# A change to a kernel

A Trainium2 kernel in raw Bass. Each change is traced through the code before it is run; then its result is given, and at the end why.

## The inputs

From the reference program:

~~~python
D_MODEL = 1024
BATCH = 1
SEQ = 256
DEPTH = 1
N_BRANCH = 4
BRANCH_WIDTH = 512
EPS = 1e-6
Q_BLOCK = 128
GM_GROUPS = 4
GM_CHUNK = 128
GM_GROUP_DIM = BRANCH_WIDTH // GM_GROUPS
DSA_HEADS = 4
DSA_HEAD_DIM = BRANCH_WIDTH // DSA_HEADS
DSA_LATENT = 128
IDX_HEADS = 4
IDX_DIM = 64
TOPK_MAX = 256
CONV_WIDTH = 3
FOX_HEADS = 4
FOX_HEAD_DIM = BRANCH_WIDTH // FOX_HEADS
W = BRANCH_WIDTH
IN_SPLITS = (
    W, W, W,
    W, DSA_LATENT, IDX_HEADS * IDX_DIM, IDX_DIM, IDX_HEADS, W,
    W, W, W, W,
    W, W, W, FOX_HEADS, W,
    N_BRANCH * D_MODEL,
)
IN_WIDTH = sum(IN_SPLITS)
N_META = 16
CHUNK = 64
META_PAD = (-N_META) % CHUNK
N_FGROUPS = 4
FGROUP_DIM = 128
F_WIDTH = N_FGROUPS * FGROUP_DIM
N_HEADS = 8
HEAD_DK = 128
HEAD_DV = 128
QK_WIDTH = N_HEADS * HEAD_DK
V_WIDTH = N_HEADS * HEAD_DV
QKV_WIDTH = 2 * QK_WIDTH + V_WIDTH
CONV_K = 5
SPLIT_SIZES = (F_WIDTH, QKV_WIDTH, V_WIDTH, 4 * N_HEADS, D_MODEL, D_MODEL)
IN_WIDTH_2 = sum(SPLIT_SIZES)
N_GROUPS = 8
def setup_inputs(seed=0):
    out = dict(first_inputs(seed))
    for name, value in second_inputs(seed + 1).items():
        if name != "x":
            out[name + "_2"] = value
    return out
def setup_inputs(seed=0):
    import zlib
    import numpy as np
    out = dict(_drawn_inputs(seed))
    spreads = {}
    factors = {'gm_ln_g': 3.941,
     'gm_ln_b': 8.0,
     'dsa_kv_g': 5.136,
     'fox_b_f': 2.703,
     'out_norm_g_2': 3.178,
     'b_router_group_2': 7.25,
     'b_router_expert_2': 7.294}
    for name, (base, spread) in spreads.items():
        noise = np.random.default_rng([zlib.crc32(name.encode()), seed]).standard_normal(out[name].shape)
        drawn = base * np.exp(spread * noise) if base else spread * noise
        out[name] = jnp.asarray(drawn.astype(out[name].dtype))
    for name, factor in factors.items():
        out[name] = (out[name] * factor).astype(out[name].dtype)
    return out
~~~

## The kernel

This version passes the check below. Parts that the changes do not touch are left out, as marked.

~~~python
from contextlib import ExitStack
import numpy as np
import concourse.bass as bass
from concourse import mybir
D = 1024
SEQ = 256
P = 128
KD = D // P
TT = SEQ // P
META = 16
LEN = SEQ + META
W1 = 512
# ... lines 13 to 16 left out
EPS = 1e-6
# ... lines 18 to 20 left out
SLOTS = 4
BLOCK = 4096
# ... lines 23 to 27 left out
COLS, _at = {}, 0
for _n, _w in (("norm_g", KD), ("final_g", KD), ("conv_w", 3 * CW), ("kv_g", 1), ("b_f", 1), ("norm1_g", KD),
               ("norm2_g", KD), ("last_g", KD), ("conv5", 5 * 24), ("out_g", 1)):
    COLS[_n] = (_at, _at + _w)
    _at += _w
N_COLS = _at
# ... lines 34 to 40 left out
        self.b, self.n, self.bank, self.order = b, n, bank, order
# ... lines 42 to 51 left out
def build(nc, A):
# ... lines 53 to 55 left out
    with ctx:
        sems = {}
        def sem(name):
            if name not in sems:
                sems[name] = ctx.enter_context(nc.semaphore(name))
            return sems[name]
        RING, ARENA = SLOTS * BLOCK, 36824
        with nc.sbuf_tensor("weights", [P, RING], f32) as weights, nc.sbuf_tensor("arena", [P, ARENA], f32) as arena:
# ... lines 64 to 70 left out
        def rounded(at, cols):
            assert at % 8 == 0
            name = f"{at}_{cols}"
            with nc.sbuf_tensor(f"below_{name}", [P, at], f32), nc.sbuf_tensor(f"rounded_{name}", [P, cols], f32r) as x:
                pass
            return x[:, :]
# ... lines 77 to 83 left out
        res = place(KD * LEN).rearrange("p (k t) -> p k t", k=KD)
        cols = place(N_COLS)
        consts_at = top[0]
        ident = place(P)
        ones = place(P)
# ... lines 89 to 91 left out
        tri = place(4 * P)
        top[0] = layer_base = -(-top[0] // 8) * 8
        def col(name, j=0):
            a = COLS[name][0]
            return cols[:, a + j:a + j + 1]
        stat_at = [0]
        def stat(n):
            a = stat_at[0]
            stat_at[0] += n
            assert stat_at[0] <= 256
            return stats[:, a:a + n]
        banks = [ctx.enter_context(nc.psum_tensor(f"bank{b}", [P, 512], f32)) for b in range(8)]
        full = [sem(f"bank{b}_full") for b in range(8)]
        free = [sem(f"bank{b}_free") for b in range(8)]
        fills, uses, turn, readers = {}, [0] * 8, {}, {}
        def fill(name, pool, block=None):
# ... lines 108 to 111 left out
            if block is not None:
                readers[block] = fills[name]
        def quarter(q):
            return slice(q % 2 * QUARTER, (q % 2 + 1) * QUARTER)
        WHOLE_SLOT = (0, 1, 0, 1, 0, 1, 0, 1, 2, 3, 0, 1)
        def whole_in(i):
# ... lines 118 to 123 stand in the diff
        GATE = {n: 14 + 3 * i for i, n in enumerate(ORDER)}
        WB = {n: 16 + 3 * i for i, n in enumerate(ORDER)}
        WO = 26
        FIN, K0, K1, V0, V1, GF, WF, Q0, Q1, ZB, GD, WD, WO2 = 28, 29, 30, 31, 32, 33, 35, 36, 37, 38, 40, 42, 44
# ... lines 128 to 132 left out
        h1_hi, h1_hi_r = chunked(both(KD * SEQ), KD)
# ... lines 134 to 154 left out
        gates_at = top[0]
# ... lines 156 to 170 left out
        rms = g_(SEQ)
        rstd1, warm = stat(TT), olat.rearrange("p h t -> p (h t)")[:, 0:512]
# ... lines 173 to 175 left out
        merged, merged_lo_r = chunked(both(KD * SEQ), KD)
        top[0] = layer_base
        hn, hn_hi_r = chunked(both(KD * LEN), KD)
# ... lines 179 to 186 left out
        hn_lo, hn_lo_r = chunked(both(KD * LEN), KD)
# ... lines 188 to 204 left out
        w_ab, w_ab_lo_r = chunked(both(KD * 32), KD)
        w_ab_hi, w_ab_hi_r = chunked(both(KD * 32), KD)
        rms2 = place(LEN)
# ... lines 208 to 215 left out
        f_T = f_T_f.rearrange("p (g t) -> p g t", g=4)
# ... lines 217 to 239 left out
        o_rn = [arena[:, zone + i * SEQ:zone + (i + 1) * SEQ] for i in range(2)]
        row_of = stat(7)
# ... lines 242 to 248 stand in the diff
        KEYS_AT = {key: i + 1 for i, key in enumerate("f00 f01 b10 b11 f10 f11".split())}
        VALUES_AT = {key: i + 1 for i, key in enumerate("b00 b01 f00 f01 b10 b11 f10 f11".split())}
        LE, GE = 0, 1
        amask = lambda m: tri[:, m * P:(m + 1) * P]
# ... lines 253 to 258 left out
        def four_of(bank, n=P, rows=P, heads=4):
# ... lines 260 to 299 left out
        r_rms, r_exp2, spare = stat(TT), stat(TT), stat(2)
# ... lines 301 to 317 left out
        def two(bank):
            return bank[:, :].rearrange("p (j t) -> p j t", j=2)
        @block.tensor
        def _(pe):
            def begin(name, pool=WK, block=None):
                fill(name, pool, block)
                f = fills[name]
                if f.n > 0:
                    pe.wait_ge(free[f.b], f.n)
                return f
            def end(f, last):
                last.then_inc(full[f.b], 1)
# ... lines 330 to 337 left out
            def project_T(names, b, x, n, stride=W1, kk=KD, per=2, pool=PJ, ready=None, column=0):
                cols, had = stride // 2, None
                for i, name in enumerate(names):
                    half, at = divmod(column + i * per * P, cols)
                    if half != had:
                        w, had = halved(b, half), half
                    f = begin(name, pool, 2 * b + half)
                    for j in range(per):
                        for k in range(kk):
                            if ready and i == j == 0:
                                signal, value = ready(k)
                                pe.wait_ge(sem(signal), value)
                            c = k * cols + at + j * P
                            last = matmul3(f.bank[:, j * n:(j + 1) * n], [m[:, c:c + P] for m in w],
                                           [m[:, k, :] for m in x], k == 0, k == kk - 1)
                    end(f, last)
# ... lines 354 to 364 left out
            def column_sums(name, src, n, done=0):
                f = begin(name)
                for k in range(KD):
                    pe.wait_ge(sem("squares"), done + k // 2 + 1)
                    last = nc.tensor.matmul(f.bank[:, 0:n], ones, src[:, k, :], start=k == 0, stop=k == KD - 1)
                end(f, last)
            def warm_up(bank, n):
                for _ in range(n):
                    nc.tensor.matmul(bank[:, :], warm[:, 0:P], warm, start=True, stop=True)
            def token_sums(name, src):
                f = begin(name)
                for t in range(TT):
                    for j in range(KD // 2):
                        if t == 0:
                            pe.wait_ge(sem("sq_pairs"), j + 2)
# ... lines 380 to 387 stand in the diff
                end(f, last)
            sq = h1_lo
            pe.wait_ge(sem("sq_pairs"), 1)
# ... lines 391 to 399 stand in the diff
            rows_of = lambda k, t=0, n=SEQ: [m[:, k, t * P:t * P + n] for m in h1]
            ff_, fk, fc = begin("f", WK, 0), begin("ki", PJ, 0), begin("c", WK, 0)
            last = {}
            for k in range(KD):
                pe.wait_ge(sem("normed"), k + 1)
# ... lines 405 to 519 left out
            for n in ORDER:
                for half in range(2):
                    project_T([f"g{n}{2 * half + j}" for j in range(2)], GATE[n] + half, h1, SEQ)
                pe.wait_ge(sem(f"y{n}"), 2)
# ... lines 524 to 537 stand in the diff
                    last = matmul3(f.bank[0:n, t * 32:(t + 1) * 32], [m[:, k, a:a + n] for m in hn_all],
                                   (w_ab_hi_r[:, k, :], w_ab_lo_r[:, k, :]), k == 0, k == KD - 1)
            end(f, last)
            project_T([f"k{h}" for h in range(4)], K0, hn_all, LEN, per=1)
            for g in range(4):
                pe.wait_ge(sem("f_T"), g + 1)
# ... lines 544 to 595 left out
            def to_tokens(kind, half, src, ready):
                pe.wait_ge(sem(f"{kind}_done"), ready)
# ... lines 598 to 911 left out
            def router_part(j):
                pe.wait_ge(sem("h2"), 2 * j + 2)
                for t, f in enumerate(logits_of):
                    for k in (2 * j, 2 * j + 1):
                        last = nc.tensor.matmul(f.bank[:, 0:72], m_T[:, k, t * P:(t + 1) * P], w_router[:, k, :],
                                                start=k == 0, stop=k == KD - 1)
# ... lines 918 to 924 stand in the diff
                                                start=k == 0, stop=k == KD - 1)
# ... lines 926 to 956 left out
            with pe.Fori(0, count) as p:
                with pe.Fori(0, N_GROUPS // 2) as pair:
                  for u in range(2):
# ... lines 960 to 976 left out
                    if u == 1:
                        pe.wait_ge(sem("odd_in"), 64 * (p * (N_GROUPS // 2) + pair) + 64)
# ... lines 979 to 998 left out
                    for i, b in enumerate((0, 1, 2, 7)):
                        for j in range(2):
                            c = (2 * i + j) * P
                            last = nc.tensor.matmul(banks[b][:, j * SEQ:(j + 1) * SEQ], yb[:, c:c + P], pick_T, start=True, stop=True)
                        last.then_inc(sem("scattered"), 1)
                read_count(pe, count)
# ... lines 1005 to 1015 stand in the diff
            last.then_inc(sem("ssq5"), 1)
        @block.scalar
        def _(act):
            halves = [0]
            def lead(n):
                for _ in range(n):
# ... lines 1022 to 1026 left out
                    for q in (2 * h, 2 * h + 1):
                        act.wait_ge(sem(f"slot{q % RAW}_in"), 16 * (q // RAW + 1))
                        nc.scalar.activation(w_hi[h % SPLIT][:, quarter(q)], raw[q % RAW], ACT.Copy).then_inc(sem("w_hi"), 1)
            def lead_for(name):
                while halves[0] < N_HALVES and readers[halves[0] - SPLIT].order < fills[name].order:
                    lead(1)
            def got(name):
                f = fills[name]
                lead_for(name)
                act.wait_ge(full[f.b], f.n + 1)
                return f
            chain = [0]
            def link(ins):
                chain[0] += 1
                ins.then_inc(sem("act_chain"), 1)
                act.wait_ge(sem("act_chain"), chain[0])
# ... lines 1043 to 1047 left out
            def quarter_hi(q):
                act.wait_ge(sem(f"slot{q % RAW}_in"), 16 * (q // RAW + 1))
                nc.scalar.activation(w_hi[q // 2][:, quarter(q)], raw[q % RAW], ACT.Copy).then_inc(sem("w_hi"), 1)
            def norm_hi(j):
                act.wait_ge(sem("h_rows"), j + 1)
                nc.scalar.activation(h1_hi_r[:, 2 * j:2 * j + 2, :], two(banks[H_BANKS[j]]), ACT.Copy).then_inc(sem("h_hi"), 1)
            sq = h1_lo
            act.wait_ge(sem("sq_pairs"), 1)
            nc.scalar.activation(nmax["f"][:, 0:1], warm[:, 0:1], ACT.Sqrt)
# ... lines 1057 to 1062 stand in the diff
            norm_hi(0)
            quarter_hi(2)
            norm_hi(1)
# ... lines 1066 to 1072 stand in the diff
                last = nc.scalar.activation(gates[:, t, 0:P], f.bank[:, t * SEQ:t * SEQ + P], ACT.Square,
                                            accum_out=css[:, t:t + 1])
            last.then_inc(sem("css"), 1)
            f = got("f")
# ... lines 1077 to 1083 stand in the diff
            link(nc.scalar.activation(ff[0:NH, 1, :], ff[0:NH, 1, :], ACT.Exp, scale=-1.0))
            nc.scalar.activation(ff[0:NH, 1, :], ff[0:NH, 1, :], ACT.Ln, bias=1.0).then_inc(sem("ln_f"), 1)
            evacuate("dq0", dq[:, 0:2, :], "dq", scale=P ** -0.5)
            evacuate("dq1", dq[:, 2:4, :], "dq", scale=P ** -0.5)
            for n, (t, odd) in enumerate(((0, 0), (0, 1), (1, 0), (1, 1))):
                f = got(f"dots{n}")
                dst = (relu0, relu1)[t][:, odd::2, :]
# ... lines 1091 to 1103 left out
            def exps(a, ts=range(TT)):
                for t in ts:
# ... lines 1106 to 1108 left out
                                                    bias=nmax[a][:, t * NH + h:t * NH + h + 1],
                                                    accum_out=psum[a][:, t * NH + h:t * NH + h + 1])
# ... lines 1111 to 1117 stand in the diff
            evacuate("dz0", y[3][:, 0:2, :], "dz", func=ACT.Silu)
# ... lines 1119 to 1128 left out
            for i, n in enumerate(ORDER):
                for j in range(4):
                    if i > 0:
                        lead_for(f"br{ORDER[i - 1]}{j}")
# ... lines 1133 to 1155 stand in the diff
            for p, t in regions:
                link(nc.scalar.activation(gx[p, t], gl[p, t], ACT.Abs))
                link(nc.scalar.activation(gx[p, t], gx[p, t], ACT.Exp, scale=-1.0))
# ... lines 1159 to 1188 left out
            def tokens(kind, half):
                dst, small = (k_tok, k_meta) if kind == "k" else (v_tok, v_meta)
# ... lines 1191 to 1247 left out
            def late_values(l):
                act.wait_ge(sem("new_v"), VALUES_AT[l.key])
                for i, h in enumerate(l.hs):
                    last = nc.scalar.activation(late_v[l.n][:, i, :], new_v[l.n][:, i, :], ACT.Copy,
                                                scale=krem[:, l.tile, l.j + h:l.j + h + 1])
# ... lines 1253 to 1346 left out
            for j in range(4):
                act.wait_ge(sem("h2"), 2 * j + 1)
                nc.scalar.activation(o_sq[:, 2 * j:2 * j + 2, :], res[:, 2 * j:2 * j + 2, META:], ACT.Square).then_inc(sem("squares"), 1)
            nc.scalar.activation(spare[:, 0:1], ones[:, 0:1], ACT.Sqrt)
            act.wait_ge(sem("variance"), 6)
            nc.scalar.activation(r_rms, r_rms, ACT.Sqrt).then_inc(sem("deviation"), 1)
# ... lines 1353 to 1369 left out
            with act.Fori(0, count) as p:
                with act.Fori(0, N_GROUPS // 2) as pair:
                  for u in range(2):
# ... lines 1373 to 1375 left out
                    nc.scalar.activation(xg[:, 0:4, :].rearrange("p k s -> p (k s)"), banks[0][:, :], ACT.Copy).then_inc(sem("xg"), 1)
                    act.wait_ge(sem("gate_up"), it + 1)
                    act.wait_ge(sem("hid"), it + 1)
                    nc.scalar.activation(act_g, banks[3][:, 0:FE], ACT.Silu).then_inc(sem("silu"), 1)
                    act.wait_ge(sem("hid_turned"), it + 1)
                    nc.scalar.activation(hid_T.rearrange("p f s -> p (f s)"), banks[4][:, 0:2 * P], ACT.Copy).then_inc(sem("hid_T"), 1)
                    act.wait_ge(sem("down"), 2 * it + 3)
                    nc.scalar.activation(yb[:, 0:512], banks[5][:, :], ACT.Copy).then_inc(sem("yb"), 1)
                read_count(act, count)
            for j in range(4):
                act.wait_ge(sem("moe_done"), 1)
                nc.scalar.activation(o_sq5[:, 2 * j:2 * j + 2, :], res[:, 2 * j:2 * j + 2, META:], ACT.Square).then_inc(sem("squares"), 1)
# ... lines 1388 to 1394 stand in the diff
            def got(name):
                f = fills[name]
                dve.wait_ge(full[f.b], f.n + 1)
                return f
            chain = [0]
            def link(ins):
                chain[0] += 1
                ins.then_inc(sem("dve_chain"), 1)
                dve.wait_ge(sem("dve_chain"), chain[0])
# ... lines 1404 to 1409 left out
            sq = h1_lo
            def rms_rows(name, i, n):
                f = got(name)
                nc.vector.tensor_scalar(rms[:, 0:n], f.bank[:, 0:n], 1.0 / D, EPS, ALU.mult, ALU.add).then_inc(sem("variance"), 1)
                dve.wait_ge(sem("deviation"), i)
                link(nc.vector.reciprocal(rms[:, 0:n], rms[:, 0:n]))
                dve.sem_inc(free[f.b], 1)
            def split(x, hi, lo):
                link(nc.vector.tensor_copy(hi, x))
                link(nc.vector.tensor_tensor(lo, x, hi.bitcast(f32), ALU.subtract))
            def split_y(n, i):
                js = slice(2 * i, 2 * i + 2)
                split(y[n][:, js], y_hi[n][:, js], y_lo[n][:, js])
            nc.vector.memset(warm, 0.0).then_inc(sem("sq_pairs"), 1)
            for j in range(KD // 2):
                dve.wait_ge(sem("squares"), j + 1)
                nc.vector.tensor_tensor(sq[:, 2 * j, :], sq[:, 2 * j, :], sq[:, 2 * j + 1, :], ALU.add).then_inc(sem("sq_pairs"), 1)
            sums = got("ssq1")
            nc.vector.tensor_scalar(rstd1, sums.bank[:, 0:TT], 1.0 / D, EPS, ALU.mult, ALU.add).then_inc(sem("variance"), 1)
            dve.wait_ge(sem("deviation"), 1)
            nc.vector.reciprocal(rstd1, rstd1).then_inc(sem("rstd"), 1)
            dve.wait_ge(sem("cols_in"), 16)
            dve.wait_ge(sem("res_in"), 16)
            row_bank = got("rms_rows")
            def norm_rows(j):
# ... lines 1435 to 1437 left out
                last.then_inc(sem("h_rows"), 1)
            def norm_lo(j):
                dve.wait_ge(sem("h_hi"), j + 1)
                pair = slice(2 * j, 2 * j + 2)
                nc.vector.tensor_tensor(h1_lo_r[:, pair, :], two(banks[H_BANKS[j]]), h1_hi_r[:, pair, :].bitcast(f32),
                                        ALU.subtract).then_inc(sem("normed"), 2)
            norm_rows(0)
            norm_rows(1)
            for j in range(KD // 2):
                norm_lo(j)
# ... lines 1448 to 1455 stand in the diff
            dve.sem_inc(sem("variance"), 1)
# ... lines 1457 to 1463 stand in the diff
                dve.sem_inc(sem("cn"), 1)
# ... lines 1465 to 1527 left out
            for t in range(TT):
# ... lines 1529 to 1531 left out
                link(nc.vector.tensor_scalar(av[:, t, :], f.bank[:, :], mv[:, 2 * t:2 * t + 1], None, ALU.subtract))
                dve.sem_inc(free[f.b], 1)
# ... lines 1534 to 1540 stand in the diff
                nc.vector.tensor_tensor(av[:, t, :], av[:, t, :], ln_rows[:, W1:], ALU.add).then_inc(sem("av"), 1)
            evacuate("au0", cpad[:, 0:2, 0:SEQ])
# ... lines 1543 to 1592 left out
            for i, n in enumerate(ORDER):
                for j in range(4):
                    f = got(f"br{n}{j}")
                    dve.wait_ge(sem("gate"), 4 * i + j + 1)
                    m = merged[:, 2 * j:2 * j + 2, :]
# ... lines 1598 to 1632 stand in the diff
            ab = f.bank[:, 0:96].rearrange("p (t j) -> p t j", t=3)
# ... lines 1634 to 1964 left out
            sums = [got(f"ssq4{t}") for t in range(TT)]
            for t in range(TT):
                last = nc.vector.tensor_scalar(r_rms[:, t:t + 1], sums[t].bank[:, 0:1], 1.0 / D, EPS, ALU.mult, ALU.add)
            last.then_inc(sem("variance"), 1)
            dve.wait_ge(sem("deviation"), 6)
# ... lines 1970 to 2035 left out
            with dve.Fori(0, count) as p:
                with dve.Fori(0, N_GROUPS // 2) as pair:
                  for u in range(2):
# ... lines 2039 to 2052 left out
                    nc.vector.tensor_copy(xg[:, 4:8, :].rearrange("p k s -> p (k s)"), banks[1][:, :]).then_inc(sem("xg"), 1)
                    dve.wait_ge(sem("gathered"), 3 * it + 3)
                    nc.vector.tensor_copy(pick_T, banks[2][:, 0:SEQ]).then_inc(sem("pick_T"), 1)
                    dve.wait_ge(sem("silu"), it + 1)
                    nc.vector.tensor_tensor(hid, act_g, banks[3][:, FE:2 * FE], ALU.mult).then_inc(sem("hid"), 1)
                    dve.wait_ge(sem("down"), 2 * it + 4)
                    nc.vector.tensor_copy(yb[:, 512:D], banks[6][:, :]).then_inc(sem("yb"), 1)
                    for i, b in enumerate((0, 1, 2, 7)):
                        dve.wait_ge(sem("scattered"), 4 * it + i + 1)
                        x = res[:, 2 * i:2 * i + 2, META:]
                        nc.vector.tensor_tensor(x, x, two(banks[b]), ALU.add).then_inc(sem("added"), 1)
                read_count(dve, count)
                nc.vector.tensor_scalar(code, code, -float(CAP), None, ALU.add).then_inc(sem("code"), 1)
# ... lines 2066 to 2072 stand in the diff
            nc.vector.tensor_scalar(rstd5, banks[3][:, 0:TT], 1.0 / D, EPS, ALU.mult, ALU.add).then_inc(sem("variance"), 1)
            dve.wait_ge(sem("deviation"), 7)
            nc.vector.reciprocal(rstd5, rstd5).then_inc(sem("rstd"), 1)
            dve.wait_ge(sem("ssq5"), 2)
            for k in range(KD):
                nc.vector.scalar_tensor_tensor(out_T[:, k, :], res[:, k, META:], col("last_g", k), banks[4][:, 0:SEQ], ALU.mult,
                                               ALU.mult).then_inc(sem("final"), 1)
        @block.gpsimd
        def _(pool):
            def trail(hs):
                for q in range(2 * hs.start, 2 * hs.stop):
                    pool.wait_ge(sem("w_hi"), q + 1)
                    hi, lo = w_hi[q // 2 % SPLIT][:, quarter(q)], w_lo[q // 2 % SPLIT][:, quarter(q)]
                    nc.gpsimd.tensor_tensor(lo, raw[q % RAW], hi.bitcast(f32), ALU.subtract).then_inc(sem("w_lo"), 1)
# ... lines 2087 to 2103 left out
            for i, lanes, src in ((2, slice(0, 16), y1), (3, slice(0, 16), y1), (0, slice(16, 32), y2), (1, slice(16, 32), y2),
                                (3, slice(16, 32), y2)):
                nc.gpsimd.tensor_copy(system[q[i], lanes, q[i]], src[q[i], lanes, :]).then_inc(sem("blocks_p"), 1)
# ... lines 2107 to 2124 left out
        def _(sp):
            sp.dma_start(res, A["hcatT"]).then_inc(sem("res_in"), 16)
            sp.dma_start(arena[:, consts_at:consts_at + 4 * P], A["consts"]).then_inc(sem("consts_in"), 16)
            sp.dma_start(cols, A["cols"]).then_inc(sem("cols_in"), 16)
            for h in range(N_HALVES):
# ... lines 2130 to 2133 left out
                if h == 4:
# ... lines 2135 to 2137 left out
                    sp.dma_start(wuk, A["wuk"]).then_inc(sem("small_in"), 16)
                    sp.dma_start(wuv, A["wuv"]).then_inc(sem("small_in"), 16)
# ... lines 2140 to 2146 stand in the diff
                    sp.dma_start(tri[:, 0:4 * P], A["tri"]).then_inc(sem("second_in"), 16)
                    sp.dma_start(level_mask, A["level"]).then_inc(sem("second_in"), 16)
# ... lines 2149 to 2158 left out
            def load_gate_up(q, u, js=range(PER)):
                for j in js:
                    name = "odd_in" if u else f"slot{WHOLE_SLOT[N_BLOCKS - ZB + j]}_in"
                    src = A["gate_up"][q, j] if isinstance(q, int) else A["gate_up"][bass.ds(q, 1), j].rearrange("o p c -> (o p) c")
                    sp.dma_start(gate_up[u][j], src).then_inc(sem(name), 16)
            def load_down(q):
                for j in range(2):
                    src = A["down"][q, j] if isinstance(q, int) else A["down"][bass.ds(q, 1), j].rearrange("o p c -> (o p) c")
                    sp.dma_start(down[j], src).then_inc(sem("down_in"), 16)
# ... lines 2168 to 2197 left out
            with sp.Fori(1, n_passes * (N_GROUPS // 2) - 1) as pair:
                refill(pair)
# ... lines 2200 to 2206 stand in the diff
    f32 = np.float32
# ... lines 2208 to 2231 left out
def lay_out(I):
# ... lines 2233 to 2249 left out
    cols = [chunks(a) for a in (I["norm_g"], I["final_g"], I["conv_w"], I["dsa_kv_g"])] + [b_f]
# ... lines 2251 to 2281 left out
    got = result.results[0]["o"]
    return np.ascontiguousarray(got.transpose(2, 1, 0).reshape(1, SEQ, D))
~~~

## The check

Each version is built for the chip and then run in the instruction-level simulator with its race detector on. The run must end, and the outputs must be finite and agree with the reference within bounds. A version can fail by a data race, a semaphore race, a deadlock, NaN or inf, wrong values, a read of memory that it has not written, or a refusal by the build. The simulator fills memory that was never written with NaN and refuses most reads of bytes that still belong to an earlier tile. The race detector takes semaphore waits and drains, with what follows from them, as order. Queue order serves between TensorE's matmuls and transposes, except in the row-tile case below; on another engine it does not order a compute instruction's write after an earlier compute instruction's read, whatever the distance. It also counts as data races, when nothing orders them, two engines on one PSUM bank and 32-partition quadrant, reads included; two matmuls from different row tiles of one tiling mode into one bank and quadrant; and two Pool instructions in which different Q7 cores both read or both write the same 16 partitions, the cores being counted from each operand's start partition. A wait on an engine's compute instruction covers its earlier compute instructions. Most reads of SBUF or PSUM bytes last written under another tensor's name are refused, padding included.

## Change 1, to the kernel above

~~~diff
--- before.py
+++ after.py
@@ -118,6 +118,7 @@
             return 16 * (2 * N_HALVES // RAW + WHOLE_SLOT[:i + 1].count(WHOLE_SLOT[i]))
         PJ, WK = (0, 1, 2), (3, 4, 5, 6, 7)
         H_BANKS = (7, 1, 6, 3)
+        SQ_BANKS, HN_BANKS = (5, 6), (5, 6)
         ROWS_IN, KEYS_IN = (3, 4), (5, 6)
         INDEX, BQ, DQ, DK, DV, AV, AU, AZ, DZ, BZ, CB, CC, CX, CZ = range(14)
         ORDER = (0, 3, 2, 1)
@@ -242,7 +243,13 @@
         z_g, g_g = (ring[3][:, i * 2048:(i + 1) * 2048].rearrange("p (j k t) -> p j k t", j=4, k=2) for i in range(2))
         Z_AT = 1
         QUERIES_AT = 0
-        sq_all = arena[:, layer_base + 3 * KD * LEN:layer_base + 4 * KD * LEN].rearrange("p (k t) -> p k t", k=KD)
+        RAW_AT = layer_base + 2 * KD * LEN
+        raw_hi_r, raw_lo_r = (rounded(RING + RAW_AT + i * KD * LEN, KD * LEN).rearrange("p (k t) -> p k t", k=KD) for i in range(2))
+        sum_x, sum_g = (arena[:, RAW_AT + 2 * KD * LEN + i * 512:RAW_AT + 2 * KD * LEN + (i + 1) * 512] for i in range(2))
+        both_g, factors2 = stat(KD), stat(2 * TT)
+        meta_n = tri[:, 0:KD * META].rearrange("p (k t) -> p k t", k=KD)
+        meta_sq = arena[:, gates_at + 1024:gates_at + 1024 + KD * META].rearrange("p (k t) -> p k t", k=KD)
+        meta_var = stat(META)
         UNITS = [(1, 0), (2, 0), (1, 1), (2, 1)]
         STEPS = [[Lane(d, step, half) for half in range(2) for d in "fb"] for step in range(2)]
         META_LEVELS = 4
@@ -380,8 +387,7 @@
                         last = nc.tensor.matmul(f.bank[:, t:t + 1], src[:, 2 * j, t * P:(t + 1) * P], ones[:, 0:1],
                                                 start=j == 0, stop=j == KD // 2 - 1)
                 end(f, last)
-            def token_rows(name, column, pool=WK):
-                f = begin(name, pool)
+            def token_rows(f, column):
                 for t in range(TT):
                     last = nc.tensor.matmul(f.bank[:, t * P:(t + 1) * P], column[:, t:t + 1].to_broadcast([P, P]), ident,
                                             start=True, stop=True)
@@ -391,9 +397,12 @@
             warm_up(banks[5], 4)
             pe.wait_ge(sem("consts_in"), 16)
             token_sums("ssq1", sq)
-            warm_up(banks[5], 1)
+            f = begin("rms_rows", (2,))
+            pe.wait_ge(sem("squares"), 5)
+            for k in range(KD):
+                nc.tensor.matmul(f.bank[:, SEQ:SEQ + META], ones, meta_sq[:, k, :], start=k == 0, stop=k == KD - 1)
             pe.wait_ge(sem("rstd"), 1)
-            token_rows("rms_rows", rstd1, (2,))
+            token_rows(f, rstd1)
             warm_up(banks[5], 2)
             w = w_hi[0], w_lo[0]
             part = lambda x, c, n: [m[:, c:c + n] for m in x]
@@ -524,14 +533,29 @@
                 project_T([f"br{n}{j}" for j in range(4)], WB[n], (y_hi[n], y_lo[n]), SEQ, stride=D, kk=CW)
             for half in range(2):
                 project_T([f"wo{2 * half + j}" for j in range(2)], WO + half, (h1_hi_r, merged_lo_r), SEQ,
-                          ready=lambda k: ("merged", 4 * 3 + k // 2 + 1))
-            column_sums("ssq2", sq, SEQ, 4)
-            column_sums("ssq3", sq_all, LEN, 8)
+                          ready=lambda k: ("merged", 4 * 3 + 2 * (k // 2) + 2))
             hn_all = hn_hi_r, hn_lo_r
             hn_x = [m[:, :, META:] for m in hn_all]
-            project_T([f"fin{g}" for g in range(4)], FIN, hn_all, LEN, per=1, ready=lambda k: ("normed", KD + k + 1))
+            def fourier_in(g):
+                project_T([f"fin{g}"], FIN, (raw_hi_r, raw_lo_r), LEN, per=1, column=g * P,
+                          ready=(lambda k: ("normed", KD + k + 1)) if g == 0 else None)
+            fourier_in(0)
+            f = begin("sums")
+            for s, src in enumerate((sum_g, sum_x)):
+                pe.wait_ge(sem("sq_pairs"), 12 + s)
+                for t in range(TT):
+                    for i in range(2):
+                        last = nc.tensor.matmul(f.bank[:, 2 * s + t:2 * s + t + 1], src[:, i * SEQ + t * P:i * SEQ + (t + 1) * P],
+                                                ones[:, 0:1], start=i == 0, stop=i == 1)
+            end(f, last)
+            fourier_in(1)
+            pe.wait_ge(sem("rstd"), 2)
+            token_rows(begin("rows12"), factors2[:, 0:TT])
+            token_rows(begin("rows1", (7,)), factors2[:, TT:])
+            fourier_in(2)
+            fourier_in(3)
             pe.wait_ge(sem("second_in"), 16 * 5)
-            pe.wait_ge(sem("normed"), 2 * KD + 1)
+            pe.wait_ge(sem("normed"), 3 * KD + 1)
             f = begin("ab")
             for t, (a, n) in enumerate(((0, META), (META, P), (META + P, P))):
                 for k in range(KD):
@@ -918,7 +942,7 @@
                     if j == 3:
                         end(f, last)
             def sums_part(j):
-                pe.wait_ge(sem("squares"), 12 + j + 1)
+                pe.wait_ge(sem("squares"), 13 + j + 1)
                 for t, f in enumerate(sums_of):
                     for k in (2 * j, 2 * j + 1):
                         last = nc.tensor.matmul(f.bank[:, 0:1], o_sq[:, k, t * P:(t + 1) * P], ones[:, 0:1],
@@ -1005,11 +1029,11 @@
             for t in range(TT):
                 for j in range(KD // 2):
                     if t == 0:
-                        pe.wait_ge(sem("sq_pairs"), 5 + j + 1)
+                        pe.wait_ge(sem("sq_pairs"), 13 + j + 1)
                     last = nc.tensor.matmul(banks[3][:, t:t + 1], o_sq5[:, 2 * j, t * P:(t + 1) * P], ones[:, 0:1],
                                             start=j == 0, stop=j == KD // 2 - 1)
             last.then_inc(sem("ssq5"), 1)
-            pe.wait_ge(sem("rstd"), 2)
+            pe.wait_ge(sem("rstd"), 3)
             for t in range(TT):
                 last = nc.tensor.matmul(banks[4][:, t * P:(t + 1) * P], rstd5[:, t:t + 1].to_broadcast([P, P]), ident,
                                         start=True, stop=True)
@@ -1057,6 +1081,7 @@
             act.wait_ge(sem("res_in"), 16)
             for j in range(4):
                 nc.scalar.activation(sq[:, 2 * j:2 * j + 2, :], res[:, 2 * j:2 * j + 2, META:], ACT.Square).then_inc(sem("squares"), 1)
+            nc.scalar.activation(meta_sq, res[:, :, 0:META], ACT.Square).then_inc(sem("squares"), 1)
             for q in (0, 1): quarter_hi(q)
             act.wait_ge(sem("variance"), 1)
             nc.scalar.activation(rstd1, rstd1, ACT.Sqrt).then_inc(sem("deviation"), 1)
@@ -1066,7 +1091,10 @@
             norm_hi(2)
             quarter_hi(3)
             norm_hi(3)
-            for q in (4, 5): quarter_hi(q)
+            quarter_hi(4)
+            act.wait_ge(sem("variance"), 2)
+            nc.scalar.activation(meta_var, meta_var, ACT.Sqrt).then_inc(sem("deviation"), 1)
+            quarter_hi(5)
             halves[0] = SPLIT
             f = got("c")
             for t in range(TT):
@@ -1077,7 +1105,7 @@
             act.wait_ge(sem("cols_in"), 16)
             link(nc.scalar.activation(ff[0:NH, 0, :], f.bank[0:NH, 0:SEQ], ACT.Identity, bias=col("b_f")[0:NH]))
             act.sem_inc(free[f.b], 1)
-            act.wait_ge(sem("variance"), 2)
+            act.wait_ge(sem("variance"), 3)
             nc.scalar.activation(css, css, ACT.Sqrt).then_inc(sem("deviation"), 1)
             evacuate("qi", qi, "qiki")
             link(nc.scalar.activation(ff[0:NH, 1, :], ff[0:NH, 0, :], ACT.Abs))
@@ -1111,7 +1139,7 @@
                     last.then_inc(sem("soft_exp"), 1)
             exps("f")
             lead_for("av1")
-            act.wait_ge(sem("variance"), 3)
+            act.wait_ge(sem("variance"), 4)
             nc.scalar.activation(lnsd, lnsd, ACT.Sqrt).then_inc(sem("deviation"), 1)
             evacuate("az0", y[0][:, 0:2, :], "az", func=ACT.Silu)
             evacuate("az1", y[0][:, 2:4, :], "az", func=ACT.Silu)
@@ -1133,23 +1161,43 @@
                         act.wait_ge(sem("merged"), 4 * (i - 1) + j + 1)
                     evacuate(f"g{n}{j}", gates[:, 2 * j:2 * j + 2, :], "gate", func=ACT.Sigmoid)
             for j in range(4):
+                lead_for(f"br{ORDER[3]}{j}")
+                act.wait_ge(sem("merged"), 4 * 3 + 2 * j + 1)
+                nc.scalar.activation(h1_hi_r[:, 2 * j:2 * j + 2, :], two(fills[f"br{ORDER[3]}{j}"].bank),
+                                     ACT.Copy).then_inc(sem("h_hi"), 1)
+            for j in range(4):
                 lead_for(f"wo{j}")
                 act.wait_ge(sem("x1"), j + 1)
-                nc.scalar.activation(sq[:, 2 * j:2 * j + 2, :], res[:, 2 * j:2 * j + 2, META:], ACT.Square).then_inc(sem("squares"), 1)
-            lead_for("ssq2")
-            act.wait_ge(sem("variance"), 4)
-            nc.scalar.activation(rms, rms, ACT.Sqrt).then_inc(sem("deviation"), 1)
+                x1 = two(fills[f"wo{j}"].bank)
+                if j == 0:
+                    link(nc.scalar.activation(raw_hi_r[:, :, 0:META], meta_n, ACT.Copy))
+                pair = res[:, 2 * j:2 * j + 2, META:]
+                link(nc.scalar.activation(pair, x1, ACT.Copy))
+                for i, k in enumerate((2 * j, 2 * j + 1)):
+                    last = nc.scalar.activation(raw_hi_r[:, k, META:], x1[:, i, :], ACT.Copy, scale=both_g[:, k:k + 1])
+                last.then_inc(sem("h_hi"), 1)
+                if j > 0:
+                    act.wait_ge(sem("sq_pairs"), 5 + 2 * j)
+                of_g, of_x = (two(banks[b]) for b in SQ_BANKS)
+                for i, k in enumerate((2 * j, 2 * j + 1)):
+                    last = nc.scalar.activation(of_g[:, i, :], pair[:, i, :], ACT.Square, scale=col("final_g", k))
+                last.then_inc(sem("squares"), 1)
+                nc.scalar.activation(of_x, pair, ACT.Square).then_inc(sem("squares"), 1)
+            lead_for("fin0")
+            nc.scalar.activation(spare[:, 0:1], ones[:, 0:1], ACT.Sqrt)
+            lead_for("sums")
+            f = fills["sums"]
+            act.wait_ge(sem("variance"), 5)
+            nc.scalar.activation(f.bank[:, 8:8 + 2 * TT], factors2, ACT.Sqrt).then_inc(sem("deviation"), 1)
+            for part_hi, part_raw in ((hn_hi_r, raw_hi_r), (hn_lo_r, raw_lo_r)):
+                nc.scalar.activation(part_hi[:, :, 0:META], part_raw[:, :, 0:META].bitcast(f32), ACT.Copy)
+            lead_for("fin2")
             for j in range(4):
-                act.wait_ge(sem("final"), 2 * j + 2)
-                nc.scalar.activation(sq_all[:, 2 * j:2 * j + 2, :], res[:, 2 * j:2 * j + 2, :], ACT.Square).then_inc(sem("squares"), 1)
-            lead_for("ssq3")
-            act.wait_ge(sem("variance"), 5)
-            nc.scalar.activation(rms2, rms2, ACT.Sqrt).then_inc(sem("deviation"), 1)
-            for g in range(4):
-                f = got(f"fin{g}")
-                link(nc.scalar.activation(f_T[:, g, :], f.bank[:, 0:LEN], ACT.Copy))
-                act.sem_inc(free[f.b], 1)
-                act.sem_inc(sem("f_T"), 1)
+                act.wait_ge(sem("h_rows"), 4 + j + 1)
+                nc.scalar.activation(hn_hi_r[:, 2 * j:2 * j + 2, META:], two(banks[HN_BANKS[j % 2]]), ACT.Copy).then_inc(sem("h_hi"), 1)
+            lead_for("fin3")
+            act.wait_ge(sem("second_in"), 16 * 5)
+            nc.scalar.activation(w_ab_hi_r, w_ab, ACT.Copy).then_inc(sem("h_hi"), 1)
             regions = ((slice(0, META), slice(0, 1)), (slice(0, P), slice(1, 3)))
             lead_for("ab")
             act.wait_ge(sem("ab"), 1)
@@ -1388,7 +1436,7 @@
             act.wait_ge(sem("variance"), 7)
             nc.scalar.activation(rstd5, rstd5, ACT.Sqrt).then_inc(sem("deviation"), 1)
             for i in (1, 3):
-                act.wait_ge(sem("final"), KD + 2 * i + 2)
+                act.wait_ge(sem("final"), 2 * i + 2)
                 act.dma_start(A["o"][:, 2 * i:2 * i + 2, :], out_T[:, 2 * i:2 * i + 2, :]).then_inc(sem("out"), 16)
         @block.vector
         def _(dve):
@@ -1448,8 +1496,19 @@
                 if j + 2 < KD // 2:
                     norm_rows(j + 2)
             dve.wait_ge(sem("normed"), KD)
+            dve.sem_inc(free[sums.b], 1)
+            nc.vector.tensor_scalar(meta_var, row_bank.bank[:, SEQ:SEQ + META], 1.0 / D, EPS, ALU.mult,
+                                    ALU.add).then_inc(sem("variance"), 1)
+            link(nc.vector.tensor_tensor(both_g, cols[:, COLS["final_g"][0]:COLS["final_g"][1]],
+                                         cols[:, COLS["norm1_g"][0]:COLS["norm1_g"][1]], ALU.mult))
+            dve.wait_ge(sem("deviation"), 2)
+            meta_row = row_bank.bank[:, SEQ + META:SEQ + 2 * META]
+            link(nc.vector.reciprocal(meta_row, meta_var))
+            for k in range(KD):
+                last = nc.vector.scalar_tensor_tensor(meta_n[:, k, :], res[:, k, 0:META], col("norm1_g", k), meta_row,
+                                                      ALU.mult, ALU.mult)
+            link(last)
             dve.sem_inc(free[row_bank.b], 1)
-            dve.sem_inc(free[sums.b], 1)
             f = got("c")
             dve.wait_ge(sem("css"), 1)
             link(nc.vector.tensor_scalar(css, css, 1.0 / P, EPS, ALU.mult, ALU.add))
@@ -1457,7 +1516,7 @@
             for t in range(TT):
                 nc.vector.tensor_scalar(wi[:, t * NH:(t + 1) * NH], f.bank[:, t * SEQ + P:t * SEQ + P + NH],
                                         NH ** -0.5 * IDX ** -0.5, None, ALU.mult)
-            dve.wait_ge(sem("deviation"), 2)
+            dve.wait_ge(sem("deviation"), 3)
             link(nc.vector.reciprocal(css, css))
             for t in range(TT):
                 link(nc.vector.tensor_scalar(cn[:, t, :], f.bank[:, t * SEQ:t * SEQ + P], css[:, t:t + 1], None, ALU.mult))
@@ -1534,7 +1593,7 @@
                 link(nc.vector.tensor_scalar(lnsd[:, t:t + 1], mv[:, 2 * t + 1:2 * t + 2], EPS, None, ALU.add))
             softmax_out("f")
             dve.sem_inc(sem("variance"), 1)
-            dve.wait_ge(sem("deviation"), 3)
+            dve.wait_ge(sem("deviation"), 4)
             link(nc.vector.reciprocal(lnsd, lnsd))
             for t in range(TT):
                 link(nc.vector.scalar_tensor_tensor(av[:, t, :], av[:, t, :], lnsd[:, t:t + 1], ln_rows[:, 0:W1], ALU.mult, ALU.mult))
@@ -1598,35 +1657,94 @@
                     g = gates[:, 2 * j:2 * j + 2, :]
                     if i == 0:
                         link(nc.vector.tensor_tensor(m, two(f.bank), g, ALU.mult))
-                    else:
-                        link(nc.vector.tensor_tensor(g, two(f.bank), g, ALU.mult))
-                        link(nc.vector.tensor_tensor(m, m, g, ALU.add))
+                        dve.sem_inc(free[f.b], 1)
+                        dve.sem_inc(sem("merged"), 1)
+                        continue
+                    link(nc.vector.tensor_tensor(two(f.bank), two(f.bank), g, ALU.mult))
+                    if i < 3:
+                        link(nc.vector.tensor_tensor(m, two(f.bank), m, ALU.add))
+                        dve.sem_inc(free[f.b], 1)
+                        dve.sem_inc(sem("merged"), 1)
+                        continue
+                    link(nc.vector.tensor_tensor(two(f.bank), two(f.bank), m, ALU.add))
+                    dve.sem_inc(sem("merged"), 1)
+                    dve.wait_ge(sem("h_hi"), 4 + j + 1)
+                    js = slice(2 * j, 2 * j + 2)
+                    link(nc.vector.tensor_tensor(merged_lo_r[:, js], two(f.bank), h1_hi_r[:, js].bitcast(f32), ALU.subtract))
                     dve.sem_inc(free[f.b], 1)
-                    if i == 3:
-                        js = slice(2 * j, 2 * j + 2)
-                        split(merged[:, js], h1_hi_r[:, js], merged_lo_r[:, js])
                     dve.sem_inc(sem("merged"), 1)
             for j in range(4):
                 f = got(f"wo{j}")
-                r = res[:, 2 * j:2 * j + 2, META:]
-                link(nc.vector.tensor_tensor(r, r, two(f.bank), ALU.add))
-                dve.sem_inc(free[f.b], 1)
+                x1 = two(f.bank)
+                link(nc.vector.tensor_tensor(x1, x1, res[:, 2 * j:2 * j + 2, META:], ALU.add))
                 dve.sem_inc(sem("x1"), 1)
-            rms_rows("ssq2", 4, SEQ)
+                dve.wait_ge(sem("h_hi"), 8 + j + 1)
+                if j == 0:
+                    link(nc.vector.tensor_tensor(raw_lo_r[:, :, 0:META], meta_n, raw_hi_r[:, :, 0:META].bitcast(f32), ALU.subtract))
+                for i, k in enumerate((2 * j, 2 * j + 1)):
+                    last = nc.vector.scalar_tensor_tensor(raw_lo_r[:, k, META:], x1[:, i, :], both_g[:, k:k + 1],
+                                                          raw_hi_r[:, k, META:].bitcast(f32), ALU.mult, ALU.subtract)
+                link(last)
+                dve.sem_inc(sem("normed"), 2)
+                dve.sem_inc(free[f.b], 1)
+                for s, dst in enumerate((sum_g, sum_x)):
+                    dve.wait_ge(sem("squares"), 5 + 2 * j + s + 1)
+                    b = banks[SQ_BANKS[s]]
+                    if j == 0:
+                        link(nc.vector.tensor_copy(dst, b[:, :]))
+                    else:
+                        link(nc.vector.tensor_tensor(dst, b[:, :], dst, ALU.add))
+                    dve.sem_inc(sem("sq_pairs"), 1)
+            sums = got("sums")
+            of_g, of_x = sums.bank[:, 0:TT], sums.bank[:, TT:2 * TT]
+            nc.vector.tensor_scalar(factors2[:, TT:], of_x, 1.0 / D, EPS, ALU.mult, ALU.add)
+            link(nc.vector.tensor_scalar(factors2[:, 0:TT], of_x, EPS / D, EPS * EPS, ALU.mult, ALU.add))
+            nc.vector.scalar_tensor_tensor(factors2[:, 0:TT], of_g, 1.0 / D, factors2[:, 0:TT], ALU.mult,
+                                           ALU.add).then_inc(sem("variance"), 1)
+            dve.wait_ge(sem("deviation"), 5)
+            link(nc.vector.reciprocal(factors2, sums.bank[:, 8:8 + 2 * TT]))
+            dve.sem_inc(sem("rstd"), 1)
+            dve.sem_inc(free[sums.b], 1)
+            rows12 = got("rows12")
+            def hn_rows(j):
+                for i, k in enumerate((2 * j, 2 * j + 1)):
+                    last = nc.vector.scalar_tensor_tensor(banks[HN_BANKS[j % 2]][:, i * SEQ:(i + 1) * SEQ], res[:, k, META:],
+                                                          both_g[:, k:k + 1], rows12.bank[:, 0:SEQ], ALU.mult, ALU.mult)
+                last.then_inc(sem("h_rows"), 1)
+            def hn_low(j):
+                dve.wait_ge(sem("h_hi"), 12 + j + 1)
+                pair = slice(2 * j, 2 * j + 2)
+                link(nc.vector.tensor_tensor(hn_lo_r[:, pair, META:], two(banks[HN_BANKS[j % 2]]),
+                                             hn_hi_r[:, pair, META:].bitcast(f32), ALU.subtract))
+                dve.sem_inc(sem("normed"), 2)
+            def take_fourier(g):
+                f = got(f"fin{g}")
+                nc.vector.tensor_tensor(f_T[:, g, META:], f.bank[:, META:LEN], rms2[:, 0:SEQ], ALU.mult)
+                link(nc.vector.tensor_copy(f_T[:, g, 0:META], f.bank[:, 0:META]))
+                dve.sem_inc(free[f.b], 1)
+                dve.sem_inc(sem("f_T"), 1)
+            hn_rows(0)
+            hn_rows(1)
+            link(nc.vector.tensor_copy(rms2[:, 0:SEQ], rows12.bank[:, 0:SEQ]))
+            take_fourier(0)
+            hn_low(0)
+            hn_rows(2)
+            take_fourier(1)
+            hn_low(1)
+            hn_rows(3)
+            hn_low(2)
+            hn_low(3)
+            take_fourier(2)
+            take_fourier(3)
+            dve.sem_inc(free[rows12.b], 1)
+            f = got("rows1")
             for k in range(KD):
-                nc.vector.scalar_tensor_tensor(res[:, k, META:], res[:, k, META:], col("final_g", k), rms, ALU.mult,
-                                               ALU.mult).then_inc(sem("final"), 1)
-            f = got("ssq3")
-            nc.vector.tensor_scalar(rms2, f.bank[:, 0:LEN], 1.0 / D, EPS, ALU.mult, ALU.add).then_inc(sem("variance"), 1)
-            dve.wait_ge(sem("deviation"), 5)
-            link(nc.vector.reciprocal(rms2, rms2))
+                last = nc.vector.scalar_tensor_tensor(res[:, k, META:], res[:, k, META:], col("final_g", k), f.bank[:, 0:SEQ],
+                                                      ALU.mult, ALU.mult)
+            link(last)
             dve.sem_inc(free[f.b], 1)
-            for k in range(KD):
-                nc.vector.scalar_tensor_tensor(hn_hi_r[:, k, :], res[:, k, :], col("norm1_g", k), rms2, ALU.mult, ALU.mult)
-                link(nc.vector.scalar_tensor_tensor(hn_lo[:, k, :], res[:, k, :], col("norm1_g", k), rms2, ALU.mult, ALU.mult))
-                nc.vector.tensor_tensor(hn_lo_r[:, k, :], hn_lo[:, k, :], hn_hi_r[:, k, :].bitcast(f32), ALU.subtract).then_inc(sem("normed"), 1)
-            dve.wait_ge(sem("second_in"), 16 * 5)
-            split(w_ab, w_ab_hi_r, w_ab_lo_r)
+            dve.wait_ge(sem("h_hi"), 17)
+            link(nc.vector.tensor_tensor(w_ab_lo_r, w_ab, w_ab_hi_r.bitcast(f32), ALU.subtract))
             dve.sem_inc(sem("normed"), 1)
             regions = ((slice(0, META), slice(0, 1)), (slice(0, P), slice(1, 3)))
             f = got("ab")
@@ -2066,7 +2184,7 @@
                 dve.wait_ge(sem("code"), p + 1)
             dve.sem_inc(sem("moe_done"), 1)
             for j in range(KD // 2):
-                dve.wait_ge(sem("squares"), 16 + j + 1)
+                dve.wait_ge(sem("squares"), 17 + j + 1)
                 nc.vector.tensor_tensor(o_sq5[:, 2 * j, :], o_sq5[:, 2 * j, :], o_sq5[:, 2 * j + 1, :],
                                         ALU.add).then_inc(sem("sq_pairs"), 1)
             dve.wait_ge(sem("ssq5"), 1)
@@ -2140,7 +2258,7 @@
                     sp.dma_start(wsT, A["wsT"]).then_inc(sem("ws_in"), 16)
                     sp.dma_start(bs[0:1, :], A["bs"]).then_inc(sem("small_in"), 16)
                 if h == 2 * FIN + 3:
-                    sp.wait_ge(sem("final"), KD)
+                    sp.wait_ge(sem("normed"), 2 * KD)
                     sp.dma_start(dft_d, A["dft_d"]).then_inc(sem("second_in"), 16)
                     sp.dma_start(dft_l, A["dft_l"]).then_inc(sem("second_in"), 16)
                     sp.dma_start(w_ab, A["w_ab"]).then_inc(sem("second_in"), 16)
@@ -2200,7 +2318,7 @@
             sp.wait_ge(sem("down"), n_passes * (2 * N_GROUPS))
             load_down(N_GROUPS - 1)
             for i in (0, 2):
-                sp.wait_ge(sem("final"), KD + 2 * i + 2)
+                sp.wait_ge(sem("final"), 2 * i + 2)
                 sp.dma_start(A["o"][:, 2 * i:2 * i + 2, :], out_T[:, 2 * i:2 * i + 2, :]).then_inc(sem("out"), 16)
             sp.wait_ge(sem("out"), 64)
 def constants():
~~~

### Trace

1. Hunks in order.
- Constants: `SQ_BANKS` and `HN_BANKS`, both (5, 6).
- Buffers: `sq_all` goes. New are `raw_hi_r`/`raw_lo_r` (2176 columns each from layer_base+4352), `sum_x`/`sum_g` (512 each), `both_g`, `factors2`, `meta_n` on `tri`, `meta_sq` on the gates, `meta_var`.
- PE start: `token_rows` takes a fill; meta sums go into bank 2, columns 256..271.
- PE middle: `wo` waits on `merged` change; ssq2/ssq3 go; fin is split around `sums`, `rows12`, `rows1`.
- PE end: waits on `squares`, `sq_pairs`, `rstd`.
- ACT: meta square, meta sqrt, renumbered waits, merged-hi, raw-hi, squares into PSUM, hn-hi, w_ab-hi.
- DVE: meta normalisation, in-place PSUM merge, raw-lo, sums, hn, Fourier evacuation, residual scale.
- SP: `final` waits renumbered, one becomes `normed` 16.

2. Do the cumulative counts still meet their waits?
- `squares`: 4, meta 5, eight more give 13, o_sq 17, o_sq5 21. Waits are `13 + j + 1` and `17 + j + 1`.
- `sq_pairs`: memset 1, four pairs 5, eight sums 13, then 14..17. Waits are `13 + j + 1`; `12 + s` matches sum_g at 12 and sum_x at 13.
- `variance`/`deviation`: ssq1 1, meta 2, css 3, lnsd 4, factors 5, r_rms 6, rstd5 7.
- `normed`: 8, raw 16, hn 24, w_ab 25; PE waits `3 * KD + 1` = 25.
- `rstd`: 1, 2, 3.
- `final` now has only the last eight increments, so `2 * i + 2` is right.
- `h_hi`: 4, merged 8, raw 12, hn 16, w_ab 17; the DVE waits are 5..8, 9..12, 13..16, 17.
All agree.

3. Meta path. PE waits `squares` 5, writes bank 2 columns 256..271 (`start` at k=0), then `token_rows` writes columns 0..255. A later start clears bits, not data, as the Trainium skill's PSUM page says, so the finished meta sums stay. DVE reads them after `got("rms_rows")`, signals variance 2, and ACT takes the root between quarters 4 and 5. DVE depends there only on norm_hi(3), issued earlier on ACT, so no cycle forms. `meta_row` goes to the same bank before `free`. The `meta_n` product has one PSUM input (`meta_row`) and SBUF `res`. `cols` was awaited by `cols_in`.

4. Can the tri load overwrite `meta_n` early? Its readers are ACT's `raw_hi_r[:, :, 0:META]` copy and DVE's subtract, both at j=0. SP waits `normed` 16, raised by DVE after those and after `h_hi` 9. Ordered. `meta_sq` sits at gate columns 1024..1151; the css scratch touches 0..383. The gate writes come after PE products that follow the meta sums.

5. Last merge, j=0: DVE writes the br bank in place and raises `merged` 13; ACT waits `12 + 2j + 1` = 13, copies to h1_hi_r, raises `h_hi` 5; DVE waits 5, writes lo, frees the bank, raises 14. PE k=0,1 waits 14; k=6,7 waits 20. Could PE still read h1 when ACT overwrites it? Merged 13 needs br30, which PE issues after its last gate product, and matmuls complete in program order. The gate waits `4 * (i - 1) + j + 1` reach 12, matching one increment per j for i below 3.

6. wo loop. j=0: DVE adds res into PSUM, raises x1 1; ACT copies to res, writes raw_hi, raises `h_hi` 9, then squares to bank 5 (`squares` 6) and bank 6 (7). DVE waits 9, writes raw_lo, frees the wo bank, then waits 6 and 7. j=1: ACT waits `sq_pairs` 7, so both banks have been read. j=3 waits 11; DVE ends at 13. While ACT writes bank 6, DVE reads bank 5, so no shared bank. wo3 reuses the bank of wo0 in the three-bank pool; wo0 is freed after `h_hi` 9 without needing wo3.

7. Do weight leads block? quarters 0..5 set `SPLIT` = 3. lead at br32 reaches half 53, wo0 54, wo1 55, wo2 56, wo3 57, fin0 58. Now readers[56] is fin1, so `lead_for("sums")` adds nothing, and `lead_for("fin2")` takes half 59. SP issues the loads of half 59 first and only then waits for `normed` 16, raised during wo3. No cycle.

8. PSUM during the second norm: bank 5 holds hn_rows(0), ACT reads it at `h_rows` 5, DVE reads it after `h_hi` 13, and only then rewrites it in hn_rows(2). Bank 6 follows likewise with 14. ACT waits h_rows 5..8, DVE supplies 4 more. Could `sums` or `rows12` land in bank 5 or 6? The WK turn before them depends on left-out fills; two WK fills replace two, and `rows1` is pinned to 7. The printed lines show no clash but do not settle the turn. `ab` waits `normed` 25, past every hn use.

9. Factors. With A = mean(g²x²) and B = mean(x²), the product of the two rstds is 1/sqrt(A + eps·(B + eps)). The lines form `of_x·EPS/D + EPS·EPS` plus `of_g/D`: equal. Sum columns 0..1 hold g, 2..3 hold x, matching `of_g`, `of_x`. Fourier tokens get `rms2`; meta columns are already normalised. rows1 then scales res by final_g, after hn_rows has read the raw values. ACT's root goes to columns 8..11 of the sums bank, after variance 5; the reciprocal waits deviation 5.

10. Handoffs. ACT's meta copies into hn_hi/hn_lo follow variance 5, so PE has finished wo, and raw_lo is complete. PE sees them through h_hi and `normed` 25. w_ab is read by ACT after `second_in` 80, by DVE after `h_hi` 17. fin3 takes fin0's bank, freed by `take_fourier(0)`, which precedes hn_low(0). No dead wait. Each new DVE operation has at most one PSUM tensor input; its outputs to PSUM are fp32.

11. Space. `stats` grows by 28 of 256 columns; the total cannot be formed. Whether f_T, the dft buffers, hn_lo, w_ab or live layer-one data overlap layer_base+4352..9727 turns on left-out placements. `rounded` needs a multiple of 8: 16384, layer_base, 4352 and 2176 all are.

12. No printed line yields a failure. The riskiest new access is the shared use of banks 5 and 6 outside the fill counters, closed by `act.wait_ge(sem("sq_pairs"), 5 + 2 * j)` and `dve.wait_ge(sem("h_hi"), 12 + j + 1)`. The residue is the unseen overlay and WK turn. A pass is the forecast.

Verdict before the run: it passes the check (chance of passing: 74 in 100).

### Result

The version passed the check. It also gave the right result on a Trainium2 chip.

## Why change 1 passed

A near version failed with a data race:

~~~text
RaceCondition: Single-core race (core 0)
READ(arena) without proper synchronization with prior op WRITE(arena) which is Activation instruction #6, but this READ is only synchronized with Activation instructions through #5.
Prior Instruction I-5787 : ACT Activation out=[dt.float32@arena_set+24600:[[36824, 128], [1, 128]]] in=[dt.float32@arena_set:[[36824, 128], [272, 8], [1, 16]], 0, 1, 0] func=ActivationFunctionType.Square  update:S[squares]++1
[cut]
~~~

From that version to this one:

~~~diff
--- before.py
+++ after.py
@@ -399,4 +399,5 @@
             token_sums("ssq1", sq)
             f = begin("rms_rows", (2,))
+            pe.wait_ge(sem("squares"), 5)
             for k in range(KD):
                 nc.tensor.matmul(f.bank[:, SEQ:SEQ + META], ones, meta_sq[:, k, :], start=k == 0, stop=k == KD - 1)
~~~

One place where the change could break, as the near version did, was the new meta sum. ACT issues `nc.scalar.activation(meta_sq, res[:, :, 0:META], ACT.Square)` as its sixth printed activation, after one dummy `Sqrt` and four squares. PE reads it in `nc.tensor.matmul(f.bank[:, SEQ:SEQ + META], ones, meta_sq[:, k, :], ...)`.

PE's earlier waits do not cover that write. In `token_sums` they reach `sq_pairs` 5. DVE raised that after `squares` 4, so PE is ordered only behind ACT's first five.

`pe.wait_ge(sem("squares"), 5)` closes this. The counter is 4 after the loop and 5 only after the meta square. Later `squares` increments cannot supply the fifth, since ACT issues them afterwards.

The near version lacks just that line. Its message fits: instruction #6 is a `Square` reading `[272, 8], [1, 16]`, the meta columns of `res`, and the read is synchronized only through #5. The reader is cut from the message; likely it is the `meta_sq` matmul.

The rule, that semaphore waits and what follows from them count as order, is the check's own, borne out by the message. The Trainium skill's overview likewise says engines run in parallel and synchronize only through semaphores.

The trace in hindsight. The forecast was right. Steps 2 and 3 decided it: meta brings `squares` to 5, and PE waits 5 before the meta sums. Step 3 never said that the earlier waits cover only `squares` 4.

Step 5 is false in "Merged 13 needs br30": `ORDER[3]` is 1, so it needs br10. Step 7 is false in "lead at br32 reaches half 53": the name is br12; half 53 recounts right. Neither changes the argument.

Step 12 placed the greatest risk in banks 5 and 6; the near fault lay in `meta_sq`. The unseen overlay and WK turn of steps 8 and 11 are settled for this build by the pass; `SPLIT` = 3 in step 7 is inferred from quarters 0 to 5. The chip result is reported right separately.

To carry over. When a change adds one more producer to a counted semaphore chain and a new reader on another engine, check that the reader waits for the new count, because a wait reached through a third engine may cover only the earlier producers.
